# A change to a kernel

A Trainium2 kernel in raw Bass. Each change is traced through the code before it is run; then its result is given, and at the end why.

## The inputs

From the reference program:

~~~python
D_MODEL = 1024
BATCH = 1
SEQ = 256
DEPTH = 2
N_MIXERS = 2
N_RG_LAYERS = (DEPTH + 1) // 2
N_NSA_LAYERS = DEPTH // 2
RMS_EPS = 1e-6
D_FF = 4 * D_MODEL
D_RNN = D_MODEL
RG_BLOCKS = 4
RG_BLOCK_W = D_RNN // RG_BLOCKS
CONV_W = 4
RG_C = 8.0
N_HEADS = 16
HEAD_DIM = D_MODEL // N_HEADS
N_KV_GROUPS = 4
HEADS_PER_GROUP = N_HEADS // N_KV_GROUPS
CMP_LEN = 32
CMP_STRIDE = 16
CMP_RATIO = CMP_LEN // CMP_STRIDE
SLC_LEN = 64
N_SELECT = 16
WINDOW = 512
Q_BLOCK = 128
Q_COLS = N_HEADS * HEAD_DIM
KV_COLS = N_KV_GROUPS * HEAD_DIM
GATE_COLS = 3 * N_HEADS
NSA_IN_COLS = Q_COLS + 6 * KV_COLS + GATE_COLS
ALIBI_MAX = 8.0
NEG_INF = -1e30
FORCE_BONUS = 1e4
CHUNK = 64
N_A = DEPTH // 2
N_B = DEPTH - N_A
ALPHA = (2.0 * DEPTH) ** 0.25
BETA = (8.0 * DEPTH) ** -0.25
A_HEAD_DIM = 64
A_HEADS = D_MODEL // A_HEAD_DIM
LORA_W = 64
LORA_A = 64
LORA_G = 128
GN_EPS = 64e-5
B_HEAD_DIM = 64
B_HEADS = D_MODEL // (2 * B_HEAD_DIM)
SUBLN_EPS = 1e-5
REL_BUCKETS = 32
REL_MAX_DIST = 128
def setup_inputs(seed=0):
    out = dict(first_inputs(seed))
    for name, value in second_inputs(seed + 1).items():
        if name != "x":
            out[name + "_2"] = value
    return out
def setup_inputs(seed=0):
    import zlib
    import numpy as np
    out = dict(_drawn_inputs(seed))
    spreads = {}
    factors = {'norm_mix': 4.052,
     'norm_final': 2.861,
     'rg_b_a': 8.0,
     'rg_b_x': 8.0,
     'nsa_b_gate': 51.377,
     'nsa_pe_k': 60.474,
     'nsa_pe_v': 39.862,
     'a_w1_2': 5.345,
     'a_w2_2': 5.247,
     'a_a0_2': 6.697,
     'a_lnx_g_2': 16.612,
     'a_lnx_b_2': 44.118,
     'b_lam_2': 3.976,
     'b_subln_g_2': 5.523,
     'norm_ffn': 3.864}
    for name, (base, spread) in spreads.items():
        noise = np.random.default_rng([zlib.crc32(name.encode()), seed]).standard_normal(out[name].shape)
        drawn = base * np.exp(spread * noise) if base else spread * noise
        out[name] = __import__('jax').numpy.asarray(drawn.astype(out[name].dtype))
    for name, factor in factors.items():
        out[name] = (out[name] * factor).astype(out[name].dtype)
    return out
~~~

## The kernel

This version passes the check below. Parts that the changes do not touch are left out, as marked.

~~~python
import math
from contextlib import ExitStack
import concourse.bass as bass
import numpy as np
from concourse import mybir
P = 128
D = 1024
T = 256
NC = D // P
FF = 4 * D
TILE = 4096
RING = 3
# ... lines 13 to 16 left out
DEPTH = 2
ALPHA = (2.0 * DEPTH) ** 0.25
LAMBDA_INIT = 0.8 - 0.6 * math.exp(-0.3 * 1)
HEADS = 16
DH = 64
CMP_LEN, CMP_STRIDE = 32, 16
NCMP = T // CMP_STRIDE - 1
CH = 64
NT = T // CH
LEVELS = 6
KAPPA = math.exp(-0.5)
MASKED = 1e30
FBLOCKS = FF // 512
NORMS = 9
# ... lines 31 to 37 stand in the diff
NTILES = len(TILE_ORDER)
TILE_AT = {name: n for n, name in enumerate(TILE_ORDER)}
QUARTERS = {"nsa_w1": 0, "rw_lora": 0, "rw_k0": 0, "rw_k1": 0}
SPLIT_AT, HIGH_SLOT, PAIR_BEFORE = {}, {}, {}
_n, _order = 0, []
for _name in TILE_ORDER:
    if QUARTERS.get(_name, 4):
        SPLIT_AT[_name] = _n
        HIGH_SLOT[_name] = len(_order) % 2
        PAIR_BEFORE[_name] = _order[-2] if len(_order) > 1 else None
        _n += QUARTERS.get(_name, 4)
        _order.append(_name)
PARAM_COLS = [("conv_w", 32), ("conv_b", 8), ("b_a", 8), ("b_x", 8), ("lam", 8),
# ... lines 51 to 54 left out
for _n, _w in PARAM_COLS:
    PARAM_AT[_n] = (NPARAM, _w)
    NPARAM += _w
CONST_COLS = [("dist", T), ("cmp_bias", 2 * 2 * 8 * NCMP), ("cmp_valid", 2), ("ident", P), ("mean_d", P),
# ... lines 59 to 61 left out
for _n, _w in CONST_COLS:
    CONST_AT[_n] = (NCONST, _w)
    NCONST += _w
# ... lines 65 to 67 left out
TURN, BANK, USE = {}, [], []
def _turns(name, n, first=None):
    TURN[name] = len(BANK)
# ... lines 71 to 75 left out
def _norm_turns(i, order, transposes=True):
    ACC[i], TR[i] = {}, {}
    for j, half in enumerate(order):
        if j == 3 and transposes:
            for n in range(2):
                _turns(("tr", i, 0, n), 1, 4 + n)
                TR[i][(0, n)] = len(BANK) - 1
        _turns(("acc", i, half), 1, j)
        ACC[i][half] = len(BANK) - 1
    if transposes:
        for n in range(2):
            _turns(("tr", i, 1, n), 1, 6 + n)
            TR[i][(1, n)] = len(BANK) - 1
def _mlp_turns(layer):
    for b in range(FBLOCKS):
        _turns(("up", layer, b), 4, 4)
    _norm_turns(2 * layer + 2, [(0, 0), (0, 1), (1, 0), (1, 1)], layer < 3)
def _mixer_turns(layer):
# ... lines 94 to 101 stand in the diff
for _n, _w in [("v", 2), ("c_in", 2), ("lam", 1), ("q", 4), ("c_hid", 1), ("gate", 1),
               ("c_k", 1), ("c_v", 2), ("gate_t", 1), ("c_score", 2), ("k", 2)]:
    _turns(_n, _w)
for _u in range(11):
    if _u == 2:
        _turns("c_pT", 2)
    if _u < 8:
        _turns(("score", _u), 4)
    if 2 <= _u <= 9:
        _turns(("pT", _u - 2), 4)
    if _u >= 3:
        _turns(("pv", _u - 3), 1)
_mixer_turns(1)
_mlp_turns(1)
for _n, _w in [("w_k", 4), ("w_h", 1), ("a_h", 1), ("g_h", 1), ("w_z", 4), ("a_z", 4), ("kk", 1), ("g_z", 4), ("kk_b", 4),
               ("w_r", 4), ("w_v", 4), ("bonus", 4), ("vt", 4), ("gram_b", 8), ("gram_l", 4), ("bt", 4),
               ("gram_k", 8), ("kt", 4)]:
    _turns(_n, _w)
# ... lines 120 to 124 left out
for _n, _w in [("gn_m", 4), ("gn_v", 1), ("gn_b", 4)]:
    _turns(_n, _w)
_mixer_turns(2)
_mlp_turns(2)
for _n, _w in [("da_v", 4), ("da_q", 4), ("da_k", 4), ("bias", 6)]:
    _turns(_n, _w)
# ... lines 131 to 141 left out
TURN_OF = {"rg_x0": ("rg_x0", 1), "rg_x1": ("rg_x1", 1), "rg_gates": (("rg_gates", 1), 3), "rg_y0": (("rg_y", 1), 0),
           "rg_y1": (("rg_y", 3), 0), "rg_o0": (("acc", 1, (1, 0)), 0), "rg_o1": (("acc", 1, (1, 1)), 0),
           "nsa_c": ("c_in", 1), "nsa_q0": ("q", 1), "nsa_q1": ("q", 3), "nsa_w1": ("c_hid", 0), "nsa_k": ("k", 1),
           "nsa_v": ("v", 1), "nsa_o0": (("acc", 3, (1, 0)), 0), "nsa_o1": (("acc", 3, (1, 1)), 0),
# ... lines 146 to 149 left out
def build(nc, weights, params, consts, rows, heads, t5, x_in, out):
# ... lines 151 to 157 left out
    with ctx:
# ... lines 159 to 161 left out
        ring = sb("ring", [P, RING, TILE])
        work_at = (nc.sbuf_base + 31) // 32 * 32
        work = sb("work", [P, 17, NC * T])
# ... lines 165 to 175 left out
        low = nc.alloc_sbuf_tensor_at("w_low", [P, RING, TILE], f32r, offset=ring_at)
        high = over("w_high", 0, [P, 2, TILE])
# ... lines 178 to 180 left out
        spread_at = (con_at + 4 * (T + 2 * 2 * 8 * NCMP + 2 - D)) // 32 * 32
# ... lines 182 to 188 left out
        RG_H, RG_XC, RG_R, RG_I, RG_A, RG_U, RG_Y = 6, 8, 11, 12, 13, 14, 15
# ... lines 190 to 192 left out
        NSA_Q = 6
# ... lines 194 to 197 left out
        c_s = work[:, 13, 1024:1024 + 480].rearrange("p (a n) -> p a n", n=NCMP)
        c_blocks = work[:, 12, 0:2 * CMP_LEN * 2 * NCMP].rearrange("p (v l n) -> p v l n", v=2, l=CMP_LEN)
# ... lines 200 to 206 left out
        c_hid = small[:, 256:256 + 4 * NCMP].rearrange("p (v n) -> p v n", v=2)
        c_k = small[:, 320:320 + 2 * NCMP]
        gates = small[:, 352:448].rearrange("p (q b h) -> p q b h", q=2, b=3)
# ... lines 210 to 241 left out
        def sig(name):
            if name not in sems:
                sems[name] = ctx.enter_context(nc.semaphore(name))
            return sems[name]
        slot_full = [sig(f"slot_full{i}") for i in range(RING)]
        bank_filled = sig("bank_filled")
# ... lines 248 to 254 left out
        def cst(name, parts=slice(0, P)):
# ... lines 256 to 259 left out
        def chunks(i):
            return work[:, i, :].rearrange("p (c t) -> p c t", c=NC)
        def view(ap, pattern):
            return bass.AP(ap.tensor, ap.offset, [list(ap.ap[0])] + [list(d) for d in pattern])
        def bank(q, n=512):
            return psum[:, BANK[q], 0:n]
        def bank2(q, a=2):
            return psum[:, BANK[q], :].rearrange("p (a t) -> p a t", a=a)
        def half(i):
            return slice(64 * i, 64 * i + 64)
# ... lines 270 to 291 left out
            def done(self, ins, name):
                self.n[name] = self.n.get(name, 0) + 1
                self.last = name
                ins.then_inc(sig(name), 1)
            def taken(self, ins, q):
                self.last = f"bank_taken{BANK[q]}"
                self.n[self.last] = USE[q] + 1
                ins.then_inc(bank_taken[BANK[q]], 1)
# ... lines 300 to 303 left out
        def _(sp):
# ... lines 305 to 311 left out
            for quarter in range(4):
                f = slice(1024 * quarter, 1024 * quarter + 1024)
# ... lines 314 to 329 left out
        def _(pe):
            mm = nc.tensor.matmul
# ... lines 332 to 334 left out
            def idle(q, n):
                for _ in range(n):
                    mm(bank(q), zeros[:, :], view(zeros[:, 0:1], [[0, 512]]), start=True, stop=True)
# ... lines 338 to 349 left out
            def product(out, w_hi, w_lo, x_hi, x_lo, start, stop):
                mm(out, w_hi, x_hi, start=start, stop=False)
                mm(out, w_hi, x_lo, start=False, stop=False)
                return mm(out, w_lo, x_hi, start=False, stop=stop)
# ... lines 354 to 365 left out
            def project(name, q, src, ready=None, warm=0, beside=None, ms=range(4)):
                w_hi, w_lo = split_tile(name)
                for m in ms:
# ... lines 369 to 372 left out
                    for k in range(NC):
# ... lines 374 to 378 left out
                        last = product(bank2(q + m // 2)[:, m % 2, :], w_hi[:, at:at + P], w_lo[:, at:at + P],
# ... lines 380 to 384 left out
            def project_whole(name, q, src, ready=None, warm=0):
                w = whole_tile(name)
                for m in range(4):
# ... lines 388 to 391 left out
                    for k in range(NC):
                        if m == 0 and ready:
                            ready(k)
                        last = mm(bank2(q + m // 2)[:, m % 2, :], w[:, k * 512 + m * P:k * 512 + m * P + P],
# ... lines 396 to 398 left out
            def project_tokens(name, turns, src, ready=None, beside=None):
                w_hi, w_lo = split_tile(name)
                for th, q in enumerate(turns):
                    t = slice(P * th, P * th + P)
                    open_bank(q)
                    for k in range(NC):
# ... lines 405 to 408 left out
                        f = slice(k * 512, k * 512 + 512)
                        mm(bank(q), src[:, k, 0, t], w_hi[:, f], start=(k == 0), stop=False)
                        mm(bank(q), src[:, k, 0, t], w_lo[:, f], start=False, stop=False)
                        last = mm(bank(q), src[:, k, 1, t], w_hi[:, f], start=False, stop=(k == NC - 1))
# ... lines 413 to 427 left out
            def mlp(layer, warm):
# ... lines 429 to 451 left out
                for b in range(FBLOCKS):
# ... lines 453 to 467 left out
                    def down(m, th, n, pairs, start, stop):
                        for i, (a, w) in enumerate(pairs):
                            f = slice(m * D + n * 512, m * D + n * 512 + 512)
                            last = mm(bank(acc[(th, n)]), up_split[:, m, a, P * th:P * th + P], w[:, f],
# ... lines 472 to 512 left out
            project("rg_x0", TURN["rg_x0"], act_split, lambda k: acts_in(0, k), warm=6)
            pe.wait_ge(params_in, 16)
            pe.wait_ge(sig("t5_in"), 16)
            q = TURN["tv"]
            open_bank(q)
            mm(psum[0:8, BANK[q], 0:384], col("rel_bias", 0, 8)[0:32, :], t5_onehot,
               start=True, stop=True).then_inc(bank_filled, 1)
            project("rg_x1", TURN["rg_x1"], act_split)
            def gate_blocks(i):
                w_hi, w_lo = split_tile("rg_gates")
                for quarter in range(4):
                    quarter_in("rg_gates", quarter)
                for blk in (2 * i, 2 * i + 1):
                    pe.wait_ge(sig("xc_split"), blk + 1)
                    for g in range(2):
                        q = TURN[("rg_gates", i)] + 2 * (blk % 2) + g
                        open_bank(q)
                        for m in range(2):
                            for k in range(2):
                                at = ((g * 4 + blk) * 2 + k) * 256 + m * P
                                last = product(bank2(q)[:, m, :], w_hi[:, at:at + P], w_lo[:, at:at + P],
# ... lines 534 to 543 stand in the diff
                    pe.wait_ge(sig("hy_split"), k // 2 + 1)
            project_out("rg_o", 1, xc_split, first_half(hy_in))
            pe.wait_ge(sig("consts_in"), 32)
            mlp(0, 2)
            def first_values(i):
                def ready(th, k):
                    if k % 4 == 0:
                        read_out(pe, TR[i][(th, k // 4)])
                return ready
            def second_norm(i):
                def beside(th, k):
                    if (th, k) in ((0, 5), (0, 6)):
                        norm(i, 1, halves=(k - 5,))
# ... lines 557 to 562 left out
            mm(bank(q, 2), cst("mean_d", slice(0, 64)), small[0:64, SM_LAM:SM_LAM + 2],
# ... lines 564 to 568 left out
            def compress(step):
                for l in (2 * step % CMP_LEN, 2 * step % CMP_LEN + 1):
# ... lines 571 to 573 left out
                    for hf in range(2):
                        last = mm(psum[half(hf), BANK[hid], kv * 32:kv * 32 + 2 * NCMP],
                                  w_cmp[half(hf), (kv * CMP_LEN + l) * DH:(kv * CMP_LEN + l + 1) * DH],
                                  c_blocks[half(hf), kv, l, :], start=(l == 0), stop=(l == CMP_LEN - 1))
# ... lines 578 to 583 left out
            for k in range(NC):
                f = slice(k * 48, k * 48 + 48)
# ... lines 586 to 589 left out
            q = TURN["c_k"]
            open_bank(q)
            for hf in range(2):
                last = mm(psum[half(hf), BANK[q], 0:2 * NCMP], col("w2", 0, DH)[half(hf), :],
                          c_hid[half(hf), 0, :], start=True, stop=True)
            last.then_inc(bank_filled, 1)
            for hf in range(2):
                q = TURN["c_v"] + hf
                open_bank(q)
                for c in range(2):
                    for i in range(4):
                        last = mm(psum[32 * i:32 * i + NCMP, BANK[q], c * DH:c * DH + DH],
                                  c_hid[half(hf), 1, c * NCMP:(c + 1) * NCMP], col("w2", DH, DH)[half(hf), :],
                                  start=True, stop=True)
                last.then_inc(bank_filled, 1)
            c_scores = TURN["c_score"]
            for hf in range(2):
                open_bank(c_scores + hf)
            def beside_keys(step):
                if step == 0:
                    q = TURN["gate_t"]
                    open_bank(q)
                    read_out(pe, TURN["gate"])
                    for th in range(2):
                        last = nc.tensor.transpose(bank(q)[:, th * 48:th * 48 + 48], gate_rows[:, th * P:th * P + P],
                                                   cst("ident", slice(0, 48))[:, 0:48])
                    last.then_inc(bank_filled, 1)
                if step == 3:
# ... lines 618 to 632 stand in the diff
                for th in range(2):
                    turns = [TURN[("score", j)] + 2 * th + hf for hf in range(2)]
                    for q in turns:
                        open_bank(q)
                    for br in range(2):
                        for hf, q in enumerate(turns):
                            last = mm(bank(q)[:, br * T:br * T + P * (th + 1)],
                                      chunks(NSA_Q)[half(hf), j, th * P:th * P + P],
                                      nsa_k[half(hf), br, j // 4, 0:P * (th + 1)], start=True, stop=True)
                            if br:
                                last.then_inc(bank_filled, 1)
            def compressed_transposes():
                pe.wait_ge(sig("c_probs"), 1)
# ... lines 646 to 665 left out
            def nsa_values(j):
# ... lines 667 to 671 left out
                o = [psum[half(hf), BANK[q], :] for hf in range(2)]
                for hf in range(2):
                    mm(o[hf][:, 0:T], c_v[32 * i:32 * i + NCMP, hf, c, :], c_pT[32 * i:32 * i + NCMP, hf, c, :],
                       start=True, stop=False)
                for br in range(2):
                    for hf in range(2):
                        mm(o[hf][:, P:T], nsa_v[:, 1, br, 2 * c + hf, :], nsa_pT[:, (2 * j + hf) % 4, br, T:T + P],
                           start=False, stop=False)
                    for hf in range(2):
                        last = mm(o[hf][:, 0:T], nsa_v[:, 0, br, 2 * c + hf, :], nsa_pT[:, (2 * j + hf) % 4, br, 0:T],
# ... lines 682 to 704 left out
            def lora_up(q, w, at, n, out_rows, src, ready):
                pe.wait_ge(sig("mixed"), 4 * ready)
                open_bank(q)
                for k in range(NC):
                    last = mm(psum[out_rows, BANK[q], 0:T], w[:, at + k * n:at + k * n + n], src[:, k, :],
                              start=(k == 0), stop=(k == NC - 1))
                last.then_inc(bank_filled, 1)
            def lora_down(q0, w, at, rows, hid, hid_turn):
                read_out(pe, hid_turn)
                for m in range(NC):
# ... lines 715 to 717 left out
                    last = mm(bank2(q)[:, m % 2, :], w[rows, at + m * P:at + m * P + P], hid,
# ... lines 719 to 721 left out
            def head_sums(q0, src, ready=None, counts=None):
                for i in range(4):
# ... lines 724 to 727 left out
                    mm(bank(q), cst("mean_head"), src[:, i * 512:i * 512 + 512],
                       start=True, stop=True).then_inc(bank_filled, 1)
            def head_rows(q, src, ready, counts):
                open_bank(q)
                for c in range(NC):
                    if c % 2 == 0:
                        pe.wait_ge(sig(ready), counts[c // 2])
                    last = mm(psum[0:16, BANK[q], 0:T], cst("head")[:, 14 - 2 * c:30 - 2 * c], src[:, c, :],
                              start=(c == 0), stop=(c == NC - 1))
                last.then_inc(bank_filled, 1)
            def head_spread(q0):
                for c in range(NC):
# ... lines 740 to 742 left out
                    last = mm(bank2(q)[:, c % 2, :], spread[:, c * P:c * P + P], head_rstd, start=True, stop=True)
                    if c % 2:
                        last.then_inc(bank_filled, 1)
            def per_unit(q, c0, fn, width):
                open_bank(q)
                for c in range(c0, c0 + 512 // (NT * width)):
                    for tc in range(NT):
                        for hf in range(2):
                            at = ((c - c0) * NT + tc) * width
                            lhsT, rhs = fn(half(hf), c, tc)
                            last = mm(psum[half(hf), BANK[q], at:at + width], lhsT, rhs, start=True, stop=True)
# ... lines 754 to 764 left out
            lora_up(TURN["w_h"], w, 0, 64, slice(0, 64), chunks(RW_MIX_W), 2)
            lora_up(TURN["a_h"], w, 512, 64, slice(64, 128), chunks(RW_MIX_A), 3)
            lora_up(TURN["g_h"], w, 1024, 128, slice(0, 128), chunks(RW_MIX_G), 4)
            lora_down(TURN["w_z"], w, 2048, slice(0, 64), lora_h[0:64, 0, :], TURN["w_h"])
            lora_down(TURN["a_z"], w, 2048, slice(64, 128), lora_h[64:128, 0, :], TURN["a_h"])
            head_rows(TURN["kk"], chunks(RW_TMP), "kk_sq", [1, 1, 2, 2])
            lora_down(TURN["g_z"], w, 3072, slice(0, 128), lora_h[:, 1, :], TURN["g_h"])
# ... lines 772 to 833 left out
            for tc in range(NT):
# ... lines 835 to 837 left out
                def heads(q, terms):
                    open_bank(q)
                    for c in range(NC):
                        for i, term in enumerate(terms):
                            for hf in range(2):
                                lhsT, rhs = term(half(hf), c)
                                last = mm(psum[half(hf), BANK[q], c * CH:c * CH + CH], lhsT, rhs,
# ... lines 845 to 877 left out
            for i in range(6):
                q = TURN["bias"] + i
                open_bank(q)
                mm(bank(q), cst("flip"), buf(11, 2)[:, 512 * i:512 * i + 512],
# ... lines 882 to 886 left out
            for u in range(12):
                if u < 8:
                    for sub in range(2):
                        q = TURN[("dscore", u)] + sub
                        open_bank(q)
                        mm(bank(q)[:, 0:P], chunks(DA_Q)[half(sub), u, 0:P], chunks(DA_K)[half(sub), u, 0:P],
                           start=True, stop=True)
                        mm(bank(q)[:, P:P + T], chunks(DA_Q)[half(sub), u, P:T], chunks(DA_K)[half(sub), u, :],
# ... lines 895 to 905 left out
                if 3 <= u <= 10:
# ... lines 907 to 911 left out
                    mm(bank(q)[:, 0:P], v0, da_pT[:, v % 2, 0:P], start=True, stop=True)
                    mm(bank(q)[:, P:T], v0, da_pT[:, v % 2, P:T], start=True, stop=False)
                    mm(bank(q)[:, P:T], v1, da_pT[:, v % 2, T:T + P],
                       start=False, stop=True).then_inc(bank_filled, 1)
                if u >= 5 and u % 2 == 1:
# ... lines 917 to 920 left out
                    mm(bank(q), cst("mean_d"), buf(DA_SQ)[:, i * 512:i * 512 + 512],
# ... lines 922 to 928 left out
        def _(act):
# ... lines 930 to 932 left out
            def filled(q):
                act.wait_ge(bank_filled, q + 1)
            def split(name, quarters=range(4)):
                n = TILE_AT[name]
                for quarter in quarters:
                    if n == 0:
                        act.wait_ge(sig(f"first_tile{quarter}"), 16)
                    elif quarter == 0:
                        act.wait_ge(slot_full[n % RING], 16 * (n // RING + (1 if n % RING else 0)))
                        if PAIR_BEFORE[name]:
                            tile_done(act, PAIR_BEFORE[name])
                    f = slice(1024 * quarter, 1024 * quarter + 1024)
                    A(high[:, HIGH_SLOT[name], f], ring[:, n % RING, f], ACT.Copy).then_inc(weights_high, 1)
# ... lines 946 to 958 left out
            def acts_high(i, th, n):
                q = TR[i][(th, n)]
                filled(q)
                done(A(act_split[:, 4 * n:4 * n + 4, 0, P * th:P * th + P], bank2(q, 4), ACT.Copy), "acts_high")
            def norm(i, next_tile=None):
                def out(th):
                    for n in range(2):
                        if i == 4:
                            q = TR[4][(th, n)]
                            filled(q)
                            taken(A(chunks(RW_X8)[:, 4 * n:4 * n + 4, P * th:P * th + P], bank2(q, 4), ACT.Copy), q)
# ... lines 970 to 984 left out
                for half in order[0:2]:
                    if i < 5:
                        square(i, *half)
# ... lines 988 to 1001 left out
            def mlp(layer, next_tile):
# ... lines 1003 to 1006 left out
                def first_high(th):
                    q = TURN[("up", layer, 0)] + 1 + 2 * th
                    filled(q)
                    done(A(up_split[:, :, 0, P * th:P * th + P], bank2(q, 4), ACT.Copy), "first_high")
# ... lines 1011 to 1034 left out
            norm(0, "rg_x0")
# ... lines 1036 to 1039 left out
            def conv_in(i):
                q = TURN[f"rg_x{i // 2}"] + i % 2
                filled(q)
                A(rg_xp[:, 2 * i:2 * i + 2, 3:3 + T], bank2(q), ACT.Copy)
                for m in range(2):
                    c = 2 * i + m
                    ins = A(chunks(RG_XC)[:, c, :], bank2(q)[:, m, :], ACT.Identity, scale=col("conv_w", 24 + c),
                            bias=col("conv_b", c))
                taken(ins, q)
            def xc_high(i):
                act.wait_ge(sig("conv_done"), i + 1)
                done(A(xc_split[:, 2 * i:2 * i + 2, 0, :], chunks(RG_XC)[:, 2 * i:2 * i + 2, :], ACT.Copy), "xc_high")
            split("rg_x1", [0, 1])
            conv_in(0)
            split("rg_x1", [2, 3])
            conv_in(1)
            q = TURN["tv"]
# ... lines 1057 to 1075 stand in the diff
                        filled(q)
                        for m in range(2):
                            c = 2 * blk + m
# ... lines 1079 to 1096 stand in the diff
                done(A(u, u, ACT.Sqrt, scale=0.25), "rg_root")
            split("rg_o0", [0, 1])
            for i in range(2):
                y = chunks(RG_Y)[:, 2 * i:2 * i + 2, :]
                done(A(y, y, ACT.Gelu_apprx_tanh), "rg_gelu")
            values_high(xc_split, xc_raw, 0, "hy_raw", "hy_high")
            values_high(xc_split, xc_raw, 1, "hy_raw", "hy_high")
            for i in (2, 3):
                q = TURN[("rg_y", i)]
                filled(q)
                taken(A(chunks(RG_Y)[:, 2 * i:2 * i + 2, :], bank2(q), ACT.Gelu_apprx_tanh), q)
            split("rg_o0", [2, 3])
            values_high(xc_split, xc_raw, 2, "hy_raw", "hy_high")
            values_high(xc_split, xc_raw, 3, "hy_raw", "hy_high")
            split("rg_o1")
            norm(1, "up0_0")
            mlp(0, "nsa_v")
            norm(2)
            split("nsa_c")
            w_gate = col("w_gate", 0, 8 * 48)
            done(A(gate_split[:, 0, :], w_gate, ACT.Copy), "gate_high")
# ... lines 1118 to 1122 left out
            for kv in range(2):
                q = TURN["c_in"] + kv
                filled(q)
                taken(A(c_in[:, kv, :, :], bank2(q), ACT.Copy), q)
# ... lines 1127 to 1130 left out
            def queries(i):
                q = TURN["q"] + i
                filled(q)
                taken(A(chunks(NSA_Q)[:, 2 * i:2 * i + 2, :], bank2(q), ACT.Copy, scale=DH ** -0.5), q)
# ... lines 1135 to 1141 left out
            A(c_hid[:, 0, :], bank(q)[:, 0:2 * NCMP], ACT.Gelu_apprx_tanh)
            taken(A(c_hid[:, 1, :], bank(q)[:, 32:32 + 2 * NCMP], ACT.Gelu_apprx_tanh), q)
# ... lines 1144 to 1150 left out
            taken(A(nsa_k[:, 0, :, :], bank2(q), ACT.Copy), q)
# ... lines 1152 to 1155 left out
            taken(A(nsa_k[:, 1, :, :], bank2(q), ACT.Copy), q)
            for j in range(12):
# ... lines 1158 to 1180 left out
                if 3 <= j <= 6:
                    split("nsa_o0", [j - 3])
# ... lines 1183 to 1186 left out
            for i in range(4):
                q = TURN["w_k"] + i
                filled(q)
                taken(A(chunks(RW_K)[:, 2 * i:2 * i + 2, :], bank2(q), ACT.Copy), q)
# ... lines 1191 to 1203 left out
            def sigmoids(name, dst, bias):
                for c in range(NC):
                    q = TURN[name] + c // 2
                    filled(q)
                    ins = A(chunks(dst)[:, c, :], bank2(q)[:, c % 2, :], ACT.Sigmoid, bias=col(bias, c))
# ... lines 1209 to 1218 left out
            for i in range(4):
                q = TURN["g_z"] + i
                filled(q)
                taken(A(chunks(RW_G)[:, 2 * i:2 * i + 2, :], bank2(q), ACT.Copy), q)
# ... lines 1223 to 1230 left out
            def receptance(i):
                q = TURN["w_r"] + i
                filled(q)
                taken(A(chunks(RW_R)[:, 2 * i:2 * i + 2, :], bank2(q), ACT.Copy), q)
# ... lines 1235 to 1241 left out
            for i in range(4):
                q = TURN["w_v"] + i
                taken(A(chunks(RW_V)[:, 2 * i:2 * i + 2, :], bank2(q), ACT.Copy), q)
# ... lines 1245 to 1266 left out
            for i in range(4):
                s = slice(i * 512, i * 512 + 512)
# ... lines 1269 to 1279 left out
            def feature_major(name, dst, i, scale=1.0):
                q = TURN[name] + i
                filled(q)
                taken(A(chunks(dst)[:, 2 * i:2 * i + 2, :], bank2(q), ACT.Copy, scale=scale), q)
# ... lines 1284 to 1300 left out
            for u in range(14):
# ... lines 1302 to 1317 left out
                if 3 <= u <= 10:
# ... lines 1319 to 1322 left out
                    if v % 2:
                        settle()
                        s = slice((v - 1) * T, (v + 1) * T)
# ... lines 1326 to 1338 left out
        def _(dve):
# ... lines 1340 to 1342 left out
            def filled(q):
                dve.wait_ge(bank_filled, q + 1)
            def step(ins):
                done(ins, "vector_step")
            def split(name, quarters=range(4)):
                n = TILE_AT[name]
                for quarter in quarters:
                    dve.wait_ge(weights_high, SPLIT_AT[name] + quarter + 1)
                    f = slice(1024 * quarter, 1024 * quarter + 1024)
                    V.tensor_tensor(low[:, n % RING, f], ring[:, n % RING, f],
                                    high[:, HIGH_SLOT[name], f].bitcast(f32), ALU.subtract).then_inc(weights_split, 1)
# ... lines 1354 to 1381 left out
            def apply(i, th):
                dve.wait_ge(sig("norm_rstd"), 2 * i + th + 1)
                for n in range(2):
                    f = slice(512 * n, 512 * n + 512)
# ... lines 1386 to 1394 left out
            def acts_low(i, th, n):
                q = TR[i][(th, n)]
                dve.wait_ge(sig("acts_high"), 4 * (i if i < 4 else i - 1) + 2 * th + n + 1)
                t, c = slice(P * th, P * th + P), slice(4 * n, 4 * n + 4)
                taken(V.tensor_tensor(act_split[:, c, 1, t], bank2(q, 4), act_split[:, c, 0, t].bitcast(f32),
# ... lines 1400 to 1436 left out
            def mlp(layer, next_tile):
# ... lines 1438 to 1441 left out
                def first_low(th):
                    q = TURN[("up", layer, 0)] + 1 + 2 * th
                    dve.wait_ge(sig("first_high"), 2 * layer + th + 1)
                    t = slice(P * th, P * th + P)
                    taken(V.tensor_tensor(up_split[:, :, 1, t], bank2(q, 4), up_split[:, :, 0, t].bitcast(f32),
# ... lines 1447 to 1469 left out
            def values_low(dst, src, i, ready, name):
                dve.wait_ge(sig(ready), i + 1)
                c = slice(2 * i, 2 * i + 2)
# ... lines 1473 to 1475 left out
            norm(0, "rg_x0")
# ... lines 1477 to 1487 left out
            done(V.tensor_scalar(small[:, SM_HALF_A:SM_HALF_A + 8], col("b_a", 0, 8), 0.5, None, ALU.mult), "half_bias")
            done(V.tensor_scalar(small[:, SM_HALF_X:SM_HALF_X + 8], col("b_x", 0, 8), 0.5, None, ALU.mult), "half_bias")
# ... lines 1490 to 1496 left out
                        settle()
                    for c in (2 * i, 2 * i + 1):
                        xc = chunks(RG_XC)[:, c, :]
                        ins = V.scalar_tensor_tensor(xc, rg_xp[:, c, j:j + T], col("conv_w", 8 * j + c), xc,
                                                     ALU.mult, ALU.add)
                    done(ins, "vector_step" if j else "conv_done")
            def xc_low(i):
                dve.wait_ge(sig("xc_high"), i + 1)
                c = slice(2 * i, 2 * i + 2)
                done(V.tensor_tensor(xc_split[:, c, 1, :], chunks(RG_XC)[:, c, :], xc_split[:, c, 0, :].bitcast(f32),
                                     ALU.subtract), "xc_split")
            split("rg_x1", [0, 1])
            conv(0)
# ... lines 1510 to 1529 stand in the diff
                                            ALU.add, ALU.mult))
            def decay_square(i):
                s = slice(i * 1024, i * 1024 + 1024)
                dve.wait_ge(sig("rg_a2"), i + 1)
                done(V.scalar_tensor_tensor(buf(RG_U)[:, s], buf(RG_R)[:, s], 1.0, buf(RG_U)[:, s],
# ... lines 1535 to 1543 stand in the diff
                dve.wait_ge(sig("rg_root"), i + 1)
                step(V.tensor_tensor(buf(RG_U)[:, s], buf(RG_U)[:, s], buf(RG_I)[:, s], ALU.mult))
                settle()
                for c in range(4 * i, 4 * i + 4):
                    ins = V.tensor_tensor_scan(chunks(RG_H)[:, c, :], chunks(RG_A)[:, c, :], chunks(RG_U)[:, c, :],
                                               0.0, ALU.mult, ALU.add)
                step(ins)
                if i == 0:
                    split("rg_o0", [0, 1])
            settle()
            def hy(i):
                if i < 2:
                    dve.wait_ge(sig("rg_gelu"), i + 1)
                else:
                    read_out(dve, TURN[("rg_y", i)])
                c = slice(2 * i, 2 * i + 2)
                done(V.tensor_tensor(xc_raw[:, c, 1, :], chunks(RG_H)[:, c, :], chunks(RG_Y)[:, c, :], ALU.mult),
                     "hy_raw")
            def hy_low(i):
                values_low(xc_split, xc_raw, i, "hy_high", "hy_split")
            hy(0)
            hy(1)
            hy_low(0)
            hy(2)
            hy_low(1)
            hy(3)
            split("rg_o0", [2, 3])
            hy_low(2)
            hy_low(3)
            split("rg_o1")
# ... lines 1574 to 1584 left out
            for kv in range(2):
                read_out(dve, TURN["c_in"] + kv)
                for c in range(2):
                    src = view(c_in[:, kv, c, :], [[1, CMP_LEN], [CMP_STRIDE, NCMP]])
                    pe_l = view(col("pe", kv * CMP_LEN), [[1, CMP_LEN], [0, NCMP]])
                    ins = V.tensor_tensor(c_blocks[:, kv, :, c * NCMP:(c + 1) * NCMP], src, pe_l, ALU.add)
# ... lines 1591 to 1598 left out
            q = TURN["c_k"]
            filled(q)
            taken(V.tensor_copy(c_k, bank(q, 2 * NCMP)), q)
            for hf in range(2):
                q = TURN["c_v"] + hf
                filled(q)
                for i in range(4):
                    r = slice(32 * i, 32 * i + NCMP)
# ... lines 1607 to 1611 left out
            def logits(j):
# ... lines 1613 to 1616 left out
                for th in range(2):
                    nk = P * (th + 1)
                    for hf in range(2):
# ... lines 1620 to 1622 left out
                        for br in range(2):
                            at = SM_MAX + (u % 6) * 4 + th * 2 + br
                            ins = V.tensor_tensor_reduce(nsa_s[:, u % 6, th, br, 0:nk], bank2(q)[:, br, 0:nk],
# ... lines 1626 to 1630 left out
            def factors(j):
# ... lines 1632 to 1637 left out
                done(V.tensor_tensor(view(fac, shape), view(sums, shape),
                                     view(gates[:, 0, 1, j:j + 1], [[8, 2], [48, 2], [16, 2]]), ALU.mult), "factors")
            def compressed_logits():
                for hf in range(2):
# ... lines 1642 to 1644 left out
                    taken(V.tensor_tensor(s, bank(q, 256).rearrange("p (a n) -> p a n", n=16)[:, :, 0:NCMP],
                                          cst("cmp_bias").rearrange("p (h a n) -> p h a n", h=2, n=NCMP)[:, hf, :, :],
# ... lines 1647 to 1650 left out
                done(V.tensor_tensor(c_s, c_s, view(cmax, [[1, 32], [0, NCMP]]), ALU.subtract), "c_logits")
            def compressed_probs():
# ... lines 1653 to 1657 left out
                for hf in range(2):
                    for th in range(2):
                        ins = V.scalar_tensor_tensor(csum[:, (hf * 2 + th) * 8:(hf * 2 + th) * 8 + 8],
                                                     csum[:, (hf * 2 + th) * 8:(hf * 2 + th) * 8 + 8],
                                                     cst("cmp_valid")[:, th:th + 1],
                                                     gates[:, th, 0, hf * 8:hf * 8 + 8], ALU.mult, ALU.mult)
                step(ins)
                settle()
                done(V.tensor_tensor(buf(10)[:, 0:1024].rearrange("p (a n) -> p a n", n=32)[:, :, 0:NCMP], c_s,
                                     view(csum, [[1, 32], [0, NCMP]]), ALU.mult), "c_probs")
# ... lines 1668 to 1670 left out
            dve.wait_ge(sig("bias_done"), 16)
            for j in range(12):
                if j < 8:
                    logits(j)
                if 1 <= j <= 8:
                    factors(j - 1)
                if j >= 4:
                    q = TURN[("pv", j - 4)]
                    dve.wait_ge(sig("heads_high"), j - 3)
                    taken(V.tensor_tensor(act_split[:, j - 4, 1, :], bank(q, T), act_split[:, j - 4, 0, :].bitcast(f32),
                                          ALU.subtract), q)
                if 2 <= j <= 9:
                    for hf, br in ((0, 0), (0, 1), (1, 0)):
# ... lines 1684 to 1691 stand in the diff
            norm(4)
            for n in range(2):
                c = slice(4 * n, 4 * n + 4)
                for th in range(2):
                    read_out(dve, TR[4][(th, n)])
                step(V.tensor_tensor(chunks(RW_XX)[:, c, 1:T], chunks(RW_X8)[:, c, 0:T - 1], chunks(RW_X8)[:, c, 1:T],
                                     ALU.subtract))
                step(V.tensor_scalar(chunks(RW_XX)[:, c, 0:1], chunks(RW_X8)[:, c, 0:1], -1.0, None, ALU.mult))
            settle()
            def mix(i, dst, name):
                for c in range(NC):
                    ins = V.scalar_tensor_tensor(dst(c), chunks(RW_XX)[:, c, :], col("mu", 8 * i + c),
                                                 chunks(RW_X8)[:, c, :], ALU.mult, ALU.add)
# ... lines 1705 to 1779 left out
            for i in range(4):
                s = slice(512 * i, 512 * i + 512)
# ... lines 1782 to 1786 left out
            for c in range(NC):
                q = TURN["gram_b"] + c
                filled(q)
                taken(V.tensor_tensor(rw_gb[:, c, :, :], bank2(q, NT), gram_mask, ALU.mult), q)
            for i in range(4):
                q = TURN["gram_l"] + i
                filled(q)
                taken(V.tensor_tensor(units_of(RW_X)[:, 8 * i:8 * i + 8, :], bank2(q, 8),
                                      view(cst("inv_mask0"), [[0, 8], [1, CH]]), ALU.mult), q)
            for c in range(NC):
                q = TURN["gram_k"] + c
                filled(q)
                taken(V.tensor_tensor(rw_gk[:, c, :, :], bank2(q, NT), gram_mask, ALU.mult), q)
# ... lines 1800 to 1811 left out
            for l in range(1, LEVELS):
                both = l < LEVELS - 1
                for i in range(4):
                    x8 = units_of(RW_X)[:, 8 * i:8 * i + 8, :]
                    y8 = y_u[:, 8 * i:8 * i + 8, :]
                    if both:
                        q = TURN[("inv_xy", l)] + 2 * i
                        filled(q + 1)
                        taken(V.tensor_tensor(x8, x8, bank2(q, 8), ALU.add), q)
# ... lines 1821 to 1824 left out
                    taken(V.tensor_tensor(y8, y8, bank2(q, 8), ALU.add), q)
# ... lines 1826 to 1860 left out
            def gn_out(i):
                q = TURN["gn_b"] + i
                c = slice(2 * i, 2 * i + 2)
                filled(q)
                y = chunks(RW_YO)[:, c, :]
                taken(V.tensor_tensor(y, y, bank2(q), ALU.mult), q)
# ... lines 1867 to 1888 left out
            for u in range(15):
# ... lines 1890 to 1929 left out
                if u >= 8 and u % 2 == 0:
                    i = (u - 8) // 2
                    c = slice(2 * i, 2 * i + 2)
# ... lines 1933 to 1943 left out
        def _(pool):
# ... lines 1945 to 1968 left out
            read_out(pool, TURN["tv"])
# ... lines 1970 to 2008 left out
def _tiles(w):
    return [w[:, i * 512:i * 512 + 512].reshape(8, P, 512).transpose(1, 0, 2).reshape(P, TILE)
            for i in range(w.shape[1] // 512)]
def _down(w):
    return [w[i * 512:i * 512 + 512].reshape(4, P, D).transpose(1, 0, 2).reshape(P, TILE)
# ... lines 2014 to 2016 left out
def _cols(v):
    return np.asarray(v).reshape(-1, P).T
# ... lines 2019 to 2024 left out
def _consts():
# ... lines 2026 to 2030 left out
    n = np.arange(NCMP)
    bias = np.zeros((P, 2, 2, 8, NCMP))
    for hf in range(2):
        for th in range(2):
# ... lines 2035 to 2037 left out
    c["cmp_bias"] = bias.reshape(P, -1)
# ... lines 2039 to 2047 left out
                                    for l in range(LEVELS)], 1)
    c["inv_mask0"] = (s > t) & (s >> 1 == t >> 1)
    c["diag"] = s == t
    c["flip"] = np.eye(P)[::-1]
    rel = np.arange(384) - 255
    a = np.abs(rel)
    nf = np.maximum(a, 1).astype(np.float32)
    large = 8 + (np.log(nf / np.float32(8)) / np.float32(math.log(16.0)) * np.float32(8)).astype(np.int32)
    bucket = np.where(rel > 0, 16, 0) + np.where(a < 8, a, np.minimum(large, 15))
    t5 = (np.arange(32)[:, None] == bucket[None, :]).astype(np.float32)
    return np.concatenate([np.asarray(c[name], np.float32).reshape(P, w) for name, w in CONST_COLS], 1), t5
def _weights(i):
    t = []
    w = i["rg_w_in"][0]
    t += _tiles(w[:, D:])
    y0, y1 = _tiles(w[:, :D])
    gates = np.stack([i["rg_w_a"][0], i["rg_w_x"][0]]).reshape(2, 4, 2, P, 256)
    t += [y0, gates.transpose(3, 0, 1, 2, 4).reshape(P, TILE), y1]
    t += _tiles(i["rg_w_out"][0]) + _mlp(i["mlp_w_up"][0], i["mlp_w_down"][0])
    w = i["nsa_w_in"][0]
    order = np.concatenate([np.arange(h * DH, h * DH + DH) for h in _head_order()])
    kv = [w[:, D + b * 256:D + b * 256 + 256] for b in range(6)]
    t += _tiles(np.concatenate([kv[3], kv[5]], 1))
    t += _tiles(np.concatenate([kv[0], kv[1]], 1))
    w1 = np.stack([i["nsa_w1_k"][0], i["nsa_w1_v"][0]]).reshape(2, CMP_LEN, DH, DH)
    w1 = w1.transpose(2, 0, 1, 3).reshape(DH, TILE)
    t += _tiles(w[:, :D][:, order])
    t.append(np.concatenate([w1, w1], 0))
    t += _tiles(np.concatenate([kv[2], kv[4]], 1))
    t += _tiles(i["nsa_w_out"][0][order]) + _mlp(i["mlp_w_up"][1], i["mlp_w_down"][1])
    t += _tiles(i["a_w_k_2"][0])
    lora = [i[n][0].reshape(8, P, -1).transpose(1, 0, 2).reshape(P, -1) for n in ("a_w1_2", "a_a1_2", "a_g1_2")]
    lora += [np.concatenate([i["a_w2_2"][0], i["a_a2_2"][0]], 0), i["a_g2_2"][0]]
    t.append(np.concatenate(lora, 1))
# ... lines 2082 to 2087 left out
def _params(i):
# ... lines 2089 to 2091 left out
    v["w_gate"] = i["nsa_w_in"][0][:, D + 6 * 256:][:, cols].reshape(8, P, 48).transpose(1, 0, 2).reshape(P, -1)
    v["b_gate"] = _pad(i["nsa_b_gate"][0][cols].reshape(48, 1), 1)
# ... lines 2094 to 2102 left out
    v["subln_g"] = i["b_subln_g_2"][0].reshape(P, 1)
    v["rel_bias"] = _pad(i["rel_bias_2"], 8)
    return np.concatenate([np.asarray(v[name]).reshape(P, w) for name, w in PARAM_COLS], 1)
# ... lines 2106 to 2111 left out
def kernel(**inputs):
# ... lines 2113 to 2116 left out
    arrays = {"weights": _weights(i), "params": _params(i), "consts": consts, "rows": _rows(i),
              "heads": np.kron(np.eye(HEADS, dtype=np.float32), np.ones((1, DH), np.float32)), "t5": t5,
              "x_in": np.ascontiguousarray(i["x"][0].reshape(2, P, D).transpose(1, 0, 2))}
# ... lines 2120 to 2125 left out
    return got.transpose(1, 0, 2).reshape(1, T, D)
~~~

## The check

Each version is built for the chip and then run in the instruction-level simulator with its race detector on. The run must end, and the outputs must be finite and agree with the reference within bounds. A version can fail by a data race, a semaphore race, a deadlock, NaN or inf, wrong values, a read of memory that it has not written, or a refusal by the build. The simulator fills memory that was never written with NaN and refuses most reads of bytes that still belong to an earlier tile.

## Change 1, to the kernel above

~~~diff
--- before.py
+++ after.py
@@ -31,7 +31,7 @@
 def _mlp_tiles(layer):
     return [f"{kind}{layer}_{b}" for b in range(FBLOCKS) for kind in ("up", "down")]
 TILE_ORDER = (
-    ["rg_x0", "rg_x1", "rg_y0", "rg_gates", "rg_y1", "rg_o0", "rg_o1"] + _mlp_tiles(0)
+    ["rg_x0", "rg_x1", "rg_gates", "rg_y0", "rg_y1", "rg_o0", "rg_o1"] + _mlp_tiles(0)
     + ["nsa_v", "nsa_c", "nsa_q0", "nsa_q1", "nsa_w1", "nsa_k", "nsa_o0", "nsa_o1"] + _mlp_tiles(1)
     + ["rw_k0", "rw_k1", "rw_lora", "rw_r0", "rw_r1", "rw_v0", "rw_v1", "rw_o0", "rw_o1"] + _mlp_tiles(2)
     + ["da_v0", "da_v1", "da_q0", "da_q1", "da_k0", "da_k1", "da_o0", "da_o1"] + _mlp_tiles(3))
@@ -94,8 +94,8 @@
     _norm_turns(2 * layer + 1, [(0, 0), (1, 0), (0, 1), (1, 1)])
 _turns("first", 4, 4)
 TR[0] = {(th, n): 2 * th + n for th in range(2) for n in range(2)}
-for _n, _w in [("rg_x0", 2), ("tv", 1), ("rg_x1", 2), (("rg_y", 0), 1), (("rg_gates", 0), 4), (("rg_y", 1), 1),
-               (("rg_gates", 1), 4), (("rg_y", 2), 1), (("rg_y", 3), 1)]:
+for _n, _w in [("rg_x0", 2), ("tv", 1), ("rg_x1", 2), (("rg_gates", 0), 4), (("rg_y", 0), 1), (("rg_gates", 1), 4),
+               (("rg_y", 1), 1), (("rg_y", 2), 1), (("rg_y", 3), 1)]:
     _turns(_n, _w)
 _mixer_turns(0)
 _mlp_turns(0)
@@ -534,10 +534,10 @@
                                                xc_split[:, 2 * blk + k, 0, :], xc_split[:, 2 * blk + k, 1, :],
                                                k == 0, k == 1)
                         last.then_inc(bank_filled, 1)
+            gate_blocks(0)
             project("rg_y0", TURN[("rg_y", 0)], act_split, ms=(0, 1))
-            gate_blocks(0)
+            gate_blocks(1)
             project("rg_y0", TURN[("rg_y", 1)] - 1, act_split, ms=(2, 3))
-            gate_blocks(1)
             project("rg_y1", TURN[("rg_y", 2)], act_split)
             def hy_in(k):
                 if k % 2 == 0:
@@ -618,15 +618,14 @@
                     for i in range(4):
                         read_out(pe, TURN["q"] + i)
                     read_out(pe, TURN["c_k"])
-                if 4 <= step < 12:
-                    for th in range(2):
-                        at = (th * 8 + step - 4) * 16
+                if 4 <= step < 15:
+                    for at in range((step - 4) * 16 // 11, (step - 3) * 16 // 11):
+                        th, j = at // 8, at % 8
                         for hf in range(2):
-                            last = mm(bank(c_scores + hf)[:, at:at + NCMP],
-                                      chunks(NSA_Q)[half(hf), step - 4, th * P:th * P + P],
-                                      c_k[half(hf), ((step - 4) // 4) * NCMP:((step - 4) // 4 + 1) * NCMP],
-                                      start=True, stop=True)
-                            if (step, th) == (11, 1):
+                            last = mm(bank(c_scores + hf)[:, at * 16:at * 16 + NCMP],
+                                      chunks(NSA_Q)[half(hf), j, th * P:th * P + P],
+                                      c_k[half(hf), (j // 4) * NCMP:(j // 4 + 1) * NCMP], start=True, stop=True)
+                            if at == 15:
                                 last.then_inc(bank_filled, 1)
             project("nsa_k", TURN["k"], act_split, beside=beside_keys)
             def nsa_scores(j):
@@ -1057,19 +1056,18 @@
             filled(q)
             taken(A(tv_rows[0:8, :], psum[0:8, BANK[q], 0:384], ACT.Copy), q)
             xc_high(0)
-            split("rg_y0")
+            split("rg_gates")
             xc_high(1)
             conv_in(2)
             xc_high(2)
-            split("rg_gates")
             conv_in(3)
-            xc_high(3)
+            split("rg_y0")
             act.wait_ge(sig("tv_stored"), 16)
             def output_branch(i):
                 q = TURN[("rg_y", i)]
                 filled(q)
                 taken(A(chunks(RG_Y)[:, 2 * i:2 * i + 2, :], bank2(q), ACT.Copy), q)
-            def decay(i):
+            def gates_in(i):
                 for blk in (2 * i, 2 * i + 1):
                     for g, (dst, bias) in enumerate(((RG_R, "b_a"), (RG_I, "b_x"))):
                         q = TURN[("rg_gates", i)] + 2 * (blk % 2) + g
@@ -1079,18 +1077,22 @@
                             ins = A(chunks(dst)[:, c, :], bank2(q)[:, m, :], ACT.Tanh, scale=0.5,
                                     bias=small[:, (SM_HALF_A if g == 0 else SM_HALF_X) + c:][:, 0:1])
                         taken(ins, q)
+            def decay(i):
                 a, x2, u = (buf(b)[:, 1024 * i:1024 * i + 1024] for b in (RG_A, RG_R, RG_U))
                 act.wait_ge(sig("rg_rate"), i + 1)
                 done(A(a, x2, ACT.Exp, scale=-1.0), "rg_decay")
                 done(A(u, x2, ACT.Tanh), "rg_decay")
                 settle()
                 done(A(x2, a, ACT.Square), "rg_a2")
+            act.wait_ge(sig("half_bias"), 2)
+            gates_in(0)
+            xc_high(3)
+            decay(0)
             output_branch(0)
-            act.wait_ge(sig("half_bias"), 2)
-            decay(0)
-            output_branch(1)
+            gates_in(1)
             split("rg_y1")
             decay(1)
+            output_branch(1)
             for i in range(2):
                 act.wait_ge(sig("rg_sq"), i + 1)
                 u = buf(RG_U)[:, i * 1024:i * 1024 + 1024]
@@ -1510,20 +1512,22 @@
             split("rg_x1", [2, 3])
             conv(1)
             xc_low(0)
-            split("rg_y0")
+            split("rg_gates")
             xc_low(1)
             conv(2)
             xc_low(2)
-            split("rg_gates")
+            split("rg_y0", [0, 1])
             conv(3)
+            split("rg_y0", [2, 3])
             xc_low(3)
             def rate(i):
-                s = slice(i * 1024, i * 1024 + 1024)
                 for blk in range(2):
                     read_out(dve, TURN[("rg_gates", i)] + 2 * blk)
                 r4 = chunks(RG_R)[:, 4 * i:4 * i + 4, :]
                 done(V.scalar_tensor_tensor(r4, r4, 1.0, view(small[:, SM_SP + 8 + 4 * i:], [[1, 4], [0, T]]),
                                             ALU.add, ALU.mult), "rg_rate")
+            def gated_input(i):
+                s = slice(i * 1024, i * 1024 + 1024)
                 for blk in range(2):
                     read_out(dve, TURN[("rg_gates", i)] + 2 * blk + 1)
                 step(V.scalar_tensor_tensor(buf(RG_I)[:, s], buf(RG_I)[:, s], 1.0, buf(RG_XC)[:, s],
@@ -1535,9 +1539,11 @@
                                             ALU.add, ALU.mult), "rg_sq")
             dve.wait_ge(sig("sp_done"), 1)
             rate(0)
+            gated_input(0)
             decay_square(0)
+            rate(1)
             split("rg_y1")
-            rate(1)
+            gated_input(1)
             decay_square(1)
             for i in range(2):
                 s = slice(i * 1024, i * 1024 + 1024)
@@ -1684,8 +1690,8 @@
                         q = TURN[("pT", j - 2)] + 2 * hf + br
                         filled(q)
                         taken(V.tensor_copy(nsa_pT[:, (2 * j - 4 + hf) % 4, br, :], bank(q, 384)), q)
-                if 3 <= j <= 6:
-                    split("nsa_o0", [j - 3])
+                if 4 <= j <= 7:
+                    split("nsa_o0", [j - 4])
             split("nsa_o1")
             norm(3, "up1_0")
             mlp(1, None)
~~~

### Trace

1. The hunks, in order.
- `TILE_ORDER`: positions 2 and 3 become `rg_gates`, `rg_y0`. This feeds `TILE_AT`, `SPLIT_AT`, `HIGH_SLOT`, `PAIR_BEFORE` and the ring slots.
- `_turns`: gates(0) now comes before y(0), and gates(1) before y(1). This alters PSUM banks and `bank_filled` numbers.
- PE: gate_blocks(0), y0 ms (0,1), gate_blocks(1), y0 ms (2,3).
- PE `beside_keys`: 16 score pairs spread over steps 4..14, `c_score` banks.
- ACT: gates split before y0; `gates_in` cut out of `decay`; `xc_high(3)`, `output_branch(0)` and `output_branch(1)` moved.
- DVE: the same split order, y0 in two halves; `rate` cut into `rate` and `gated_input`; `rate(1)` before split y1.
- DVE: `nsa_o0` quarters at j = 4..7.

2. Turn counts. x0 has 2, tv 1, x1 2, then gates(0) 4, y(0) 1, gates(1) 4, y(1), y(2), y(3). PE issues exactly that: each `gate_blocks(i)` increments `bank_filled` four times, `project(... TURN[("rg_y", 0)], ms=(0, 1))` covers q+0, and `TURN[("rg_y", 1)] - 1` with m = 2,3 gives q+1, which is y(1). y(2) and y(3) are adjacent for `rg_y1`. The total is unchanged, and `filled(q)` counts agree.

3. `TURN_OF`. `rg_gates` ends at (("rg_gates", 1), 3), `rg_y0` at y(1), `rg_y1` at y(3). Each is still the last use of its tile.

4. Split order. Split base order is x0, x1, gates, y0, y1, o0. ACT runs x1, gates, y0, y1, o0; DVE runs x1, gates, y0 [0,1], y0 [2,3], y1, o0. Both counters rise in `SPLIT_AT` order. High slots are gates 0, y0 1, y1 0, o0 1. The pair before gates is x0, before y0 x1, before y1 gates, before o0 y0. `tile_done(act, PAIR_BEFORE[name])` guards each overwrite.

5. Does PE/ACT/DVE lock up? ACT passes xc_high(0), split gates, xc_high(1), conv_in(2), xc_high(2), conv_in(3), split y0, then waits in gates_in(0). PE fills gates(0) after `xc_split` reaches 2, which DVE gives at xc_low(0) and xc_low(1), both before anything that needs gates_in. DVE then waits for xc_high(3), which follows gates_in(0). The chain ends. decay(0) needs `rg_rate` 1, from rate(0) after xc_low(3); xc_high(3) is already issued by then.

6. Second half. gates_in(1) follows output_branch(0), which needs the y(0) fill; y0's splits are complete by then. ACT then splits y1 and waits `rg_rate` 2; DVE issues rate(1) before `split("rg_y1")`. decay(1) can proceed. output_branch(1) needs y(1), whose PE work waits for no later ACT output on the printed lines. No cycle is found; the SP body and `_turns` are omitted.

7. DVE data in the cut `rate`. `rate` reads RG_R after `read_out` of turns +0 and +2; `gated_input` reads RG_I after +1 and +3. `s` now stands in `gated_input`. decay_square(i) writes RG_U after `rg_a2`. Operands are the old ones.

8. RG_Y on ACT. output_branch(1) writes RG_Y chunks 2:4. Formerly decay(1), with its `settle()`, came between it and the in-place `A(y, y, ACT.Gelu_apprx_tanh)`. Now it follows decay(1). What orders the Gelu of i = 1? `rg_sq` 2 stems from `rg_a2` 2, which ACT signalled earlier; `slot_full` and `tile_done(act, "rg_y0")` come from SP and PE. None waits for this write's completion. Two Sqrt and two Copy instructions lie between. The Trainium skill's Vector engine page says a same-engine read-after-write with no wait can be stale, and that one intervening op removed it in measurement on that engine. For a Scalar-engine tensor write four instructions back it does not say. This stays a possible report by the race detector.

9. Scores. Step 4 gives range(0, 1), step 5 range(1, 2), step 9 range(7, 8), step 14 range(14, 16): all of 0..15 once. With at = th*8 + j, column `at * 16` equals the old `(th * 8 + j) * 16`. The increment falls at step 14, one per hf. The first `nsa_k` bank closes at m = 1, k = 7, step 15 if steps count m*8+k (that call is omitted), so `c_score` stays ahead of `k`. Queries and `c_k` are read out at step 3.

10. `nsa_o0` on DVE at j = 4..7 waits `weights_high` that ACT gives at j = 3..6. All four quarters precede `split("nsa_o1")`. PE use comes after the heads. Closed.

11. Who supplies tile 2's bytes? `TILE_AT["rg_gates"]` is now 2 and `TILE_AT["rg_y0"]` 3. The host list is built by position: `t += _tiles(w[:, D:])` gives 0 and 1, then `t += [y0, gates.transpose(3, 0, 1, 2, 4).reshape(P, TILE), y1]` gives y0 at 2, gates at 3, y1 at 4. No hunk touches `_weights`. The list carries no names, and its later order (kv 3/5, kv 0/1, queries, w1, kv 2/4) mirrors `TILE_ORDER` entry by entry, so position is the link. The SP load and the end of `_weights` are omitted; nothing printed permutes.

12. Consequence. Ring slot 2 holds y0's columns of `rg_w_in` while gate_blocks reads it as `((g * 4 + blk) * 2 + k) * 256 + m * P`. Slot 0 then holds the gate matrices while `project("rg_y0", ...)` reads them at `k * 512 + m * P`. Both tiles are [128, 4096], so shapes, DMA sizes and semaphores all fit. The recurrence and input gates for every channel use foreign weights, and half of the Gelu branch does too. Tanh bounds the gates, so values stay finite, but the RG mixer output is different in every channel and flows through the rest of the network.

13. Weighing. The weight order mismatch is certain on every schedule and gives finite, wrong outputs. The unsettled Gelu of step 8 might be reported earlier as a race, but four instructions separate it and no printed line shows how the detector treats that distance. Deadlock and count errors were not found. The forecast is wrong values from swapped gate and y0 tiles, with a data race as the second candidate.

Verdict before the run: it gives wrong values (chance of passing: 4 in 100).

### Result

The version failed with a data race.

~~~text
RaceCondition: Single-core race (core 0)
READ(work) without proper synchronization with prior op WRITE(work) which is Activation instruction #73, but this READ is only synchronized with Activation instructions through #72.
Prior Instruction I-11012 : ACT Activation wait:S[bank_filled]>=19 out=[dt.float32@work_set+31232:[[34816, 128], [1, 512]]] in=[dt.float32@psum_set+3072:[[4096, 128], [1, 512]], 0, 1, 0] func=ActivationFunctionType.Copy  update:S[bank_taken6]++1
Current Instruction I-11022 : ACT Activation out=[dt.float32@work_set+31232:[[34816, 128], [1, 512]]] in=[dt.float32@work_set+31232:[[34816, 128], [1, 512]], 0, 1, 0] func=ActivationFunctionType.Gelu_apprx_tanh  update:S[rg_gelu]++1
~~~

## Trying a fix

Step 8 found it: the write waiting for `bank_filled` 19 is `output_branch(1)`, turn 18, bank 6; I-11022 is the Gelu of i = 1; 31232 is RG_Y chunk 2. A wait is missing. The weight order of steps 11 and 12 is mended too.

~~~diff
--- before.py
+++ after.py
@@ -1099,4 +1099,5 @@
                 done(A(u, u, ACT.Sqrt, scale=0.25), "rg_root")
             split("rg_o0", [0, 1])
+            settle()
             for i in range(2):
                 y = chunks(RG_Y)[:, 2 * i:2 * i + 2, :]
@@ -2069,5 +2070,5 @@
     y0, y1 = _tiles(w[:, :D])
     gates = np.stack([i["rg_w_a"][0], i["rg_w_x"][0]]).reshape(2, 4, 2, P, 256)
-    t += [y0, gates.transpose(3, 0, 1, 2, 4).reshape(P, TILE), y1]
+    t += [gates.transpose(3, 0, 1, 2, 4).reshape(P, TILE), y0, y1]
     t += _tiles(i["rg_w_out"][0]) + _mlp(i["mlp_w_up"][0], i["mlp_w_down"][0])
     w = i["nsa_w_in"][0]
~~~

`settle()` likely waits for the second `rg_root`, which ACT signals after both RG_Y copies, so both Gelus are ordered; DVE's `rg_sq` does not depend on the Gelus, so no cycle appears. The host list now puts gates at 2 and y0 at 3. Left-out helpers and a later race in the moved score or `nsa_o0` work remain the risk. Chance of passing: 87 in 100.

The patched version passed the check.

The run confirms that the missing order is gone and that outputs agree; it was not run on a chip. It tests neither hunk alone, so the weight hunk is not proven by itself. The patch cures the fault and keeps the change's order. What `settle()` waits for was a guess at left-out lines. The i = 0 Gelu now waits too, though `decay(1)` had ordered its input; only the i = 1 Gelu needs it.

## Why change 1 failed

The message shows the deciding rule: a ScalarE read of what ScalarE wrote needs a wait or an explicit drain that covers the write, and program order does not count. Before the change, the `settle()` in `decay(1)` stood between `output_branch(1)` and the Gelu. The wait for `rg_sq` 2 covered the write too, because ACT then signalled `rg_a2` 2 after it; now the write comes after both.

For the weights, the host list is linked to `TILE_ORDER` by position, so both must be reordered together.

Harm from the race on a chip is unclear. The Trainium skill's Vector engine page reports stale same-engine reads, removed by one intervening Vector op. Here five ScalarE instructions intervene.

The trace in hindsight. Step 8 found the exact pair and correctly traced `rg_sq` 2 to `rg_a2` 2, ending "None waits for this write's completion". Step 13 then ranked it below the weight order, because "four instructions separate it". The check names missing order as the failure. `output_branch(0)` still had the `settle()` of `decay(1)` behind it, and `output_branch(1)` had lost it. A missing semaphore path is the same on every schedule, and the race detector stops at the access, before outputs are compared.

Step 8 also miscounts. Two Sqrt, two Copy and the Gelu of i = 0 lie between, which makes five instructions, not four.

The second fault, of steps 11 and 12, is real in the printed code: `t += [y0, gates...` disagreed with `TILE_ORDER`. The patched version corrects it. Its wrong values were never seen in a run, since the race came first.

To carry over. When a write is moved past a `settle()`, another wait, or a completion increment on its own engine that a later wait relies on, look for a wait that still covers its completion before the next same-engine read. If none does and no explicit drain stands between, this checker reports a race, even with several instructions between.
